# A change to a kernel

A Trainium2 kernel in Tile. Each change is traced through the code before it is run; then its result is given, and at the end why.

## The inputs

From the reference program:

~~~python
D_MODEL = 2048
BATCH = 1
SEQ = 512
DEPTH = 1
PLE_DIM = 256
A_HEADS = 16
A_KV_GROUPS = 4
A_REP = A_HEADS // A_KV_GROUPS
HEAD_DIM = 64
A_WIDTH = A_HEADS * HEAD_DIM
A_KV_WIDTH = A_KV_GROUPS * HEAD_DIM
CMP_LEN = 32
CMP_STRIDE = 16
CMP_RATIO = CMP_LEN // CMP_STRIDE
SEL_BLOCK = 64
SEL_TOP_N = 16
WINDOW = 512
Q_BLOCK = 128
FORCE_BONUS = 1000.0
B_WIDTH = D_MODEL // 2
B_GROUPS = 8
B_GROUP_DIM = B_WIDTH // B_GROUPS
B_CHUNK = 128
N_BRANCHES = 2
NEG = -1e30
EPS = 1e-6
IN_SPLITS = [A_WIDTH,
             6 * A_KV_WIDTH,
             3 * A_HEADS,
             A_WIDTH,
             2 * B_WIDTH,
             B_WIDTH,
             N_BRANCHES * D_MODEL]
IN_WIDTH = int(sum(IN_SPLITS))
SPLIT_IDX = [int(c) for c in np.cumsum(IN_SPLITS)[:-1]]
kernel_name = "hybrid_nsa_gmlp_gated_block"
_drawn_inputs = setup_inputs
def setup_inputs(seed: int = 0) -> dict:
    key = jax.random.key(seed)
    ks = jax.random.split(key, 24)
    f32 = jnp.float32
    nrm = lambda k, shape, sc: jax.random.normal(k, shape, f32) * sc
    L = DEPTH
    return {
        "x": nrm(ks[0], (BATCH, SEQ, D_MODEL), 1.0),
        "p": nrm(ks[1], (DEPTH, BATCH, SEQ, PLE_DIM), 1.0),
        "norm_g": 1.0 + nrm(ks[2], (L, D_MODEL), 0.05),
        "w_in": nrm(ks[3], (L, D_MODEL, IN_WIDTH), D_MODEL ** -0.5),
        "cmp_pe_k": nrm(ks[4], (L, CMP_LEN, HEAD_DIM), 0.1),
        "cmp_w1_k": nrm(ks[5], (L, CMP_LEN, HEAD_DIM, HEAD_DIM), (CMP_LEN * HEAD_DIM) ** -0.5),
        "cmp_w2_k": nrm(ks[6], (L, HEAD_DIM, HEAD_DIM), HEAD_DIM ** -0.5),
        "cmp_pe_v": nrm(ks[7], (L, CMP_LEN, HEAD_DIM), 0.1),
        "cmp_w1_v": nrm(ks[8], (L, CMP_LEN, HEAD_DIM, HEAD_DIM), (CMP_LEN * HEAD_DIM) ** -0.5),
        "cmp_w2_v": nrm(ks[9], (L, HEAD_DIM, HEAD_DIM), HEAD_DIM ** -0.5),
        "ln_v_g": 1.0 + nrm(ks[10], (L, B_WIDTH), 0.05),
        "ln_v_b": nrm(ks[11], (L, B_WIDTH), 0.02),
        "sgu_w": nrm(ks[12], (L, B_GROUPS, B_CHUNK, B_CHUNK), B_CHUNK ** -0.5),
        "sgu_b": 1.0 + nrm(ks[13], (L, B_GROUPS, B_CHUNK), 0.05),
        "w_up_a": nrm(ks[14], (L, A_WIDTH, D_MODEL), A_WIDTH ** -0.5),
        "w_up_b": nrm(ks[15], (L, B_WIDTH, D_MODEL), B_WIDTH ** -0.5),
        "w_out": nrm(ks[16], (L, D_MODEL, D_MODEL), D_MODEL ** -0.5),
        "w_ple": nrm(ks[17], (L, PLE_DIM, D_MODEL), PLE_DIM ** -0.5),
        "w_ple_gate": nrm(ks[18], (L, D_MODEL, D_MODEL), D_MODEL ** -0.5),
        "final_g": 1.0 + nrm(ks[19], (D_MODEL,), 0.05),
    }
def setup_inputs(seed=0):
    import zlib
    import numpy as np
    out = dict(_drawn_inputs(seed))
    spreads = {}
    factors = {'norm_g': 2.693,
     'cmp_pe_k': 8.0,
     'cmp_w1_k': 4.451,
     'cmp_w2_k': 4.421,
     'cmp_pe_v': 21.044,
     'ln_v_g': 8.0,
     'ln_v_b': 33.621,
     'sgu_b': 6.026}
    for name, (base, spread) in spreads.items():
        noise = np.random.default_rng([zlib.crc32(name.encode()), seed]).standard_normal(out[name].shape)
        drawn = base * np.exp(spread * noise) if base else spread * noise
        out[name] = __import__('jax').numpy.asarray(drawn.astype(out[name].dtype))
    for name, factor in factors.items():
        out[name] = (out[name] * factor).astype(out[name].dtype)
    return out
~~~

## The kernel

This version passes the check below. Parts that the changes do not touch are left out, as marked.

~~~python
import math
from collections import deque
from contextlib import ExitStack
from functools import partial
import numpy as np
import concourse.bass as bass
import concourse.tile as tile
from concourse import mybir
from concourse._compat import with_exitstack
from concourse.masks import make_identity
F32 = mybir.dt.float32
F32R = mybir.dt.float32r
# ... lines 13 to 19 left out
D = 2048
TT = S // P
KT = D // P
# ... lines 23 to 84 left out
def kernel_body(ctx: ExitStack, tc: tile.TileContext, x, p, norm_g, w_in,
# ... lines 86 to 95 left out
    stream = ctx.enter_context(tc.tile_pool(name="stream", bufs=3))
# ... lines 97 to 110 left out
    edge = ctx.enter_context(tc.tile_pool(name="edge", bufs=1, side="right"))
    steps = edge.tile([P, 56], F32, name="pad_r")
    ob_h = acts.tile([P, 8, S], F32R, name="ob_h")
    ob_l = acts.tile([P, 8, S], F32R, name="ob_l")
    actp = ctx.enter_context(tc.tile_pool(name="actp", bufs=1, side="right"))
# ... lines 116 to 141 left out
    def flush():
        todo = list(deferred)
        deferred.clear()
        for f in todo:
            f()
    def high(hi, src, scale=None):
        if scale is None:
            nc.scalar.copy(hi, src)
        else:
            nc.scalar.mul(hi, src, scale)
    def low(hi, lo, src, scale=None):
        if scale is None:
            nc.vector.tensor_tensor(out=lo, in0=src, in1=hi.bitcast(F32), op=ALU.subtract)
        else:
            nc.vector.scalar_tensor_tensor(out=lo, in0=src, scalar=scale, in1=hi.bitcast(F32),
                                           op0=ALU.mult, op1=ALU.subtract)
    def split(hi, lo, src, scale=None, later=False):
        high(hi, src, scale)
        if later:
# ... lines 161 to 164 left out
    background = deque()
    rings = {"raw": 3, "b11": 4, "b12": 4, "T": 9, "x": 9, "a": 9, "c": 9}
    ring_loads = {tag: [] for tag in rings}
    last_sub, before, spots = [], [], {}
# ... lines 169 to 192 left out
    def add_job(job):
# ... lines 194 to 197 left out
        if job.kind == "S":
            half, c2 = job.kt // 2, job.c2
            ld = {}
            if job.sums:
                for p, j in products(job):
                    c, k = {"1": (job.c0, 0), "2": (job.c0, half), "3": (c2, half)}.get(p, (0, 0))
# ... lines 204 to 208 left out
            if job.reload:
                first = [("b11", 0), ("b12", 0)] + [(t, j) for j in range(1, half // 2) for t in ("b12", "b11")]
                for tag, j in first + [(t, j) for t in ("b22", "b11'", "b21") for j in range(half // 2)]:
                    c, k = (job.c0, c2)[tag[2] == "2"], half * (tag[1] == "2") + 2 * j
# ... lines 213 to 219 left out
            groups = [[(tag, j) for j in range(half // 2) for tag in tags] for tags in
# ... lines 221 to 223 left out
            for group in groups:
                for tag, j in group:
                    c, k = (job.c0, c2)[tag[2] == "2"], half * (tag[1] == "2") + 2 * j
# ... lines 227 to 245 left out
    raw, parts = {}, {}
# ... lines 247 to 249 left out
    def load_to(i):
        while state["loads"] <= min(i, len(loads) - 1):
            tag, src, n, cols = loads[state["loads"]]
            if tag == "raw":
                t = stream.tile([P, n, cols], F32, tag="raw", name="raw")
# ... lines 255 to 267 left out
            if tag == "T":
                nc.gpsimd.dma_start(t, wide_weights(jobs[-1], "b11", 4 + state["T"]), accum_op=ALU.add)
# ... lines 270 to 319 left out
    def split_to(i, more=1, lows=True):
# ... lines 321 to 347 left out
        while state["low"] <= min(i, state["high"] - 1):
# ... lines 349 to 369 left out
            if job.wide is not None and k == "6":
                nc.gpsimd.dma_start(raw[ld["b12", n]], wide_weights(job, "b21", n), accum_op=ALU.add)
# ... lines 372 to 380 left out
    def slow_one():
        if slow:
            if state["step"] is not None:
                i = state["step"] = (state["step"] + 1) % 16
                nc.scalar.copy(steps[:, i:i + 1], eps_t)
                nc.gpsimd.tensor_copy(steps[:, 16 + i:17 + i], steps[:, i:i + 1])
            slow.popleft()()
    def pop():
# ... lines 389 to 393 left out
        while state["due"] >= 1:
            state["due"] -= 1
            if background:
                background.popleft()()
# ... lines 398 to 442 left out
    def gemm():
        si = 0
        for job in jobs:
# ... lines 446 to 448 left out
            if job.kind == "S":
                sets = {}
                quad["spare"] = {"o": "g", "g": "o", "s": "o", "t": "o"}[job.banks[0]]
                half = job.kt // 2
# ... lines 453 to 559 left out
    def run_behind():
        todo = list(lows_behind)
        lows_behind.clear()
# ... lines 563 to 577 left out
    def h_chunk(c, temps, homes):
# ... lines 579 to 612 left out
        return [partial(whole, "b", hi_t), partial(whole, "a", lo_t), s1, s2, s3, s4]
# ... lines 614 to 621 left out
    def final_kv(t, c, o, src):
        if o is None:
# ... lines 624 to 626 left out
            nc.scalar.copy(o, src)
        b = 0 if c else 1
        kv_rows[b, t] = o
        split(vt[:, b, t, :, 0:HD], vt[:, b, t, :, HD:], o[:, 256:].rearrange("p (g d) -> p g d", g=GROUPS), later=True)
        if t == 3 and not b or b and t == 1:
            later(partial(turn_k, b, t // 2))
        if t == 3:
            later(lambda: deferred.append(partial(turn_k, b, b)))
    def turn_k(b, hf):
        ps = bank("o", "ps_kt")
# ... lines 637 to 641 left out
        for a in range(2):
            for e in range(2):
                nc.scalar.copy(ob_h[rows[e], kk(b, 2 * a + e), sl], ps[rows[e], a * 256:a * 256 + 256])
        def lows():
# ... lines 646 to 650 left out
            if not b and not hf:
                deferred.append(partial(twin_keys, 0))
# ... lines 653 to 660 left out
    def evac_vcg(ps):
        for t in range(TT):
            nc.scalar.copy(vc_rows["t"][:, t], ps[t][:, :256])
        behind.append(lambda: evac_gates(ps))
    def evac_gates(ps):
        for t in range(TT):
            nc.scalar.activation(gates[:, t], ps[t][:, 256:304], AF.Tanh, scale=0.5)
        deferred.append(lambda: nc.vector.tensor_scalar(
            out=gates.rearrange("p t c -> p (t c)"), in0=gates.rearrange("p t c -> p (t c)"), scalar1=1.0, scalar2=0.5,
            op0=ALU.add, op1=ALU.mult))
    def turn_vc(a):
        ps = bank("s", "ps_vct")
# ... lines 673 to 675 left out
    qs, held = {}, []
    def evac_q(ft):
        def f(ps):
            pair = ring((0, 3, 2)[ft % 3], F32R)
            for hh in range(2):
# ... lines 681 to 686 left out
                (held if state["slot"] in ((2, 3), (4, 3)) else deferred).append(partial(low, q[a], q[b], ps[a], sc))
# ... lines 688 to 696 left out
    def evac_za(ft):
        def f(ps):
            halves = [slice(a, a + 256) for a in (256, 0) if (ft, a) in half_done]
            if halves:
                t = tmp_pool["p"].tile([P, S], F32, tag=tmp_pool["tag"], name="zt", bufs=tmp_pool["n"])
            else:
                t = o32[:, ft]
                half_done.update(((ft, 0), (ft, 256)))
            nc.scalar.activation(t, ps, AF.Tanh, scale=0.5)
            def gate():
                nc.vector.scalar_tensor_tensor(out=t, in0=t, scalar=1.0, in1=ps, op0=ALU.add, op1=ALU.mult)
                for sl in halves:
                    nc.gpsimd.tensor_tensor(out=o32[:, ft, sl], in0=o32[:, ft, sl], in1=t[:, sl], op=ALU.mult)
                if len(halves) == 1:
                    a = 256 - halves[0].start
                    nc.gpsimd.tensor_copy(o32[:, ft, a:a + 256], t[:, a:a + 256])
                    half_done.add((ft, a))
                if halves:
                    o32_complete(ft, len(halves))
            deferred.append(gate)
        return f
    xs, ys = ("g", "g", "s", "s"), ("t", "t", "o", "o")
    zs = "t", "t", "g", "g"
    tok = None
    def evac_c(which, a):
        def f(ps):
            th, tl = (tok[:, :, which, i] for i in range(2))
            src = ps.rearrange("p (n o e) -> p e o n", n=NCMP, o=8)
            halves = slice(0, 64), slice(64, 128)
            part = [(halves[e], halves[r], 2 * a + r, e) for r in range(2) for e in range(2)]
            for dst, srow, g, e in part:
                nc.scalar.copy(th[dst, :, g, :NCMP], src[srow, e])
            def rest(i):
                for dst, srow, g, e in part[2 * i:2 * i + 2]:
                    nc.vector.tensor_tensor(out=tl[dst, :, g, :NCMP], in0=src[srow, e],
                                            in1=th[dst, :, g, :NCMP].bitcast(F32), op=ALU.subtract)
                if not i:
                    lows_behind.append(partial(rest, 1))
            lows_behind.append(partial(rest, 0))
        return f
    pl_in, ple_t = {}, {}
    dram = ctx.enter_context(tc.tile_pool(name="dram", bufs=1, space=bass.MemoryType.DRAM))
    spill = dram.tile([S, D], F32, name="spill")
    o32_dram = dram.tile([P, 8, S], F32, name="o32_d")
    hsum_dram = {p: dram.tile([P, 8, S], F32R, name="hsum" + p) for p in "563"}
    oa_dram = dram.tile([P, 7, 2, 4, 256], F32R, name="oa_d")
    ob_dram = dram.tile([P, 7, 2, 4, 256], F32R, name="ob_d")
    up_sums = [{p: dram.tile([P, 4, 512], F32, name=f"t{p}{i}") for p in "5674"} for i in range(2)]
    h3_dram = dram.tile([P, 8, S], F32R, name="h3_d")
    out_sums = [{p: dram.tile([P, 8, 512], F32, name=f"o{p}{i}") for p in "5674"} for i in range(2)]
    gate_sums = dram.tile([P, 8, 2, 512], F32, name="g7")
    ws_dram = dram.tile([P, 8, P], F32, name="ws_d")
    def evac_ple(cg):
        def f(ps):
# ... lines 751 to 759 stand in the diff
    for cg in range(4):
        job = Job(f"pl{cg}", "N", w_ple, 512 * cg, 512, 2, lambda k: (pl_in["h"][:, k], pl_in["l"][:, k]),
                  evac_ple(cg), (xs, ys)[cg % 2])
        if cg == 0:
            job.per_load = 1
        add_job(job)
    def kc_job(a):
        add_job(Job(f"kc{a}", "T", w_in, C_KV + 128 * a, 128, KT, h_act, evac_c(0, a)))
    kc_job(0)
    add_job(Job("vcg", "N", w_in, ((slice(0, 256), C_KV + 256), (slice(256, 304), C_G)), 304, KT, h_act, evac_vcg,
                ("o", "o", "t", "t")))
    kc_job(1)
    def q_job(ft):
        add_job(Job(f"q{ft}", "T", w_in, C_Q + 128 * ft, 128, KT, h_act, evac_q(ft)))
    def z_job(ft):
        add_job(Job(f"za{ft}", "T", w_in, C_ZA + 128 * ft, 128, KT, h_act, evac_za(ft)))
    phase_b_units = 16 * 14
    u_dram, vn_dram, zb_dram = (dram.tile([S, 1024], F32, name=n) for n in ("u_d", "vn_d", "zb_d"))
    mix = {}
    def block(t, c):
        return slice(t * P, t * P + P), slice(c, c + 512)
    def later(f):
        deferred.append(lambda: deferred.append(f))
    def part_act(p, k, t):
        sl = slice(t * P, t * P + P)
        if p in "124":
            k, sl = k + 8 * (p != "1"), slice(t * P + 256 * (p == "4"), t * P + 256 * (p == "4") + P)
            return act_h(k, sl), act_l(k, sl)
        if p == "7":
            sl = slice(t * P + 256, t * P + 256 + P)
            return act_h(k, sl), act_l(k, sl)
        return sum_part(p, k, sl), sum_part(p, k, slice(t * P + 256, t * P + 256 + P))
    def kv_act(p, k, t):
        if p != "7":
            return part_act(p, k, t)
        return tuple(ob_h[:, k, t * P + o:t * P + o + P] for o in (0, 256))
    def evac_quad(final, place=None, tiles=True, then=None, negate=False):
        keep = {}
        def e(p, ps):
            if p in "156":
                tag, pool, bufs = {"1": ("s1", quad["pool"], 2), "5": ("hi", stream, 4), "6": ("lo", stream, 3)}[p]
                keep[p] = [pool.tile([P, 512], F32, tag=tag, name="keep" + p, bufs=bufs) for _ in range(2)]
                for t in range(2):
                    nc.scalar.copy(keep[p][t], ps[t])
                if then:
                    then(p, keep[p][1])
            elif p in "372":
                other, row, c = {"3": ("6", 0, 512), "7": ("5", 2, 512), "2": ("1", 0, 0)}[p]
                for t in range(2):
                    o = keep[other][t]
                    if place:
                        o = place(row + t, c)
                        if negate and c:
                            nc.vector.scalar_tensor_tensor(out=o, in0=ps[t], scalar=-1.0, in1=keep[other][t],
                                                           op0=ALU.mult, op1=ALU.subtract)
                        else:
                            nc.vector.tensor_tensor(out=o, in0=ps[t], in1=keep[other][t], op=ALU.add)
                        if final:
                            later(lambda o=o: final(o, o))
                        continue
                    if then and p == "7":
                        copy = quad["pool"].tile([P, 512], F32, tag="s1", name="copy7", bufs=2)
                        nc.scalar.copy(copy, ps[t])
                        def rest(o=o, t=t, copy=copy):
                            nc.vector.tensor_tensor(out=o, in0=copy, in1=o, op=ALU.add)
                            later(lambda: final(row + t, c, o, o))
                        deferred.append(rest)
                        continue
                    nc.vector.tensor_tensor(out=o, in0=ps[t], in1=o, op=ALU.add)
                    later(lambda o=o, t=t: final(row + t, c, o, o))
                if then:
                    then(p, keep[other][1])
            else:
                for t in range(2):
                    if place:
                        (final or nc.scalar.copy)(place(2 + t, 0), ps[t])
# ... lines 836 to 850 left out
    def final_u(t, c, o, src):
        nc.scalar.activation(o, src, AF.Gelu_apprx_tanh)
        later(lambda: nc.gpsimd.dma_start(u_dram[block(t, c)], o))
    def u_then(p, o):
        if p not in "12":
            return
        nc.scalar.copy(small[:, 73:74], eps_t)
# ... lines 858 to 867 left out
    def final_vn(t, c, o, src):
        nc.scalar.activation(o, src, AF.Gelu_apprx_tanh)
        def rest():
            nc.vector.bn_stats(bst[:, t, c // 512], o)
            nc.gpsimd.dma_start(vn_dram[block(t, c)], o)
        later(rest)
    def final_zb(t, c, o, src):
        g = mix["pool"].tile([P, 512], F32, tag="v", name="g", bufs=2)
        nc.scalar.activation(g, src, AF.Tanh, scale=0.5)
        def rest():
            nc.vector.scalar_tensor_tensor(out=o, in0=g, scalar=1.0, in1=src, op0=ALU.add, op1=ALU.mult)
            nc.gpsimd.dma_start(zb_dram[block(t, c)], o)
        deferred.append(rest)
# ... lines 881 to 886 left out
    gate_dram = [dram.tile([S, D], F32, name=f"gate{n}") for n in range(2)]
# ... lines 888 to 892 left out
    for q, (c, n) in enumerate(((0, 0), (0, 1), (1024, 0), (1024, 1))):
        add_job(Job(f"m{q}", "S", w_in, C_M + D * n + c, 512, KT, part_act, evac_quad(final_gate(n, c)),
# ... lines 895 to 908 left out
    def gate_a(cg, t):
        o = parts_of["h"][cg][:, t]
        nc.vector.scalar_tensor_tensor(out=o, in0=parts_of["l"][cg][:, t], scalar=1.0, in1=o,
                                       op0=ALU.add, op1=ALU.mult)
    def final_up(i):
        def f(t, c, o, src):
            g, m = (parts_of[n][2 * i + c // 512] for n in "lh")
            nc.vector.scalar_tensor_tensor(out=g[:, t], in0=g[:, t], scalar=1.0, in1=src, op0=ALU.add, op1=ALU.mult)
            if not c:
                f = lambda: add(m[:, t], m[:, t], g[:, t])
                for _ in range(i * (1 + t // 2)):
                    f = partial(deferred.append, f)
                deferred.append(f)
            elif t % 2:
                nc.gpsimd.dma_start(m[:, t - 1:t + 1], g[:, t - 1:t + 1], accum_op=ALU.add)
        return f
    for i in range(2):
        add_job(Job(f"ua{i}", "S", w_up_a, 1024 * i, 512, 8, slot_act(oa_slot), evac_quad(None, lambda t, c, i=i: place_up_a(t, 1024 * i + c), negate=True),
                    (("o", "t", "s"), ("g", "t", "s"))[i]))
    for i in range(2):
        add_job(Job(f"ub{i}", "S", w_up_b, 1024 * i, 512, 8, slot_act(ob_slot), evac_quad(final_up(i), tiles=False),
                    (("o", "t", "s"), ("g", "t", "s"))[i], sums=up_sums[i]))
    x_tiles = {}
    x2_dram = dram.tile([S, D], F32, name="x2_d")
    x2t_dram = dram.tile([P, 2, 4, S], F32R, name="x2t_d")
    s3x_dram = dram.tile([P, 2, 8, 256], F32R, name="s3x_d")
    def add_x(cg, t, src):
        o = x_tiles[cg][t]
        nc.vector.tensor_tensor(out=o, in0=o, in1=src, op=ALU.add if cg in (0, 3) else ALU.subtract)
    def evac_out(p, ps):
        added = {"1": 0, "2": 0, "7": 2, "4": 2, "6": 2}.get(p)
        negated = {"1": 0, "7": 2, "5": 2, "3": 0}.get(p)
        for t in range(2 if negated is not None else 0):
            o = stream.tile([P, 512], F32, tag="hi", name="term", bufs=4)
            nc.scalar.mul(o, ps[t], -1.0)
            nc.gpsimd.dma_start(x2_dram[block(negated + t, 512)], o, accum_op=ALU.add)
        for t in range(2 if added is not None else 0):
            add_x(0, added + t, ps[t])
        if p == "4":
            later(lambda: store_x2(0))
    add_job(Job("wo0", "S", w_out, 0, 512, KT, part_act, evac_out, ("t", "g", "s", "o"), order=LATE, bank_of=LATE_BANK,
                sums=out_sums[0]))
    add_job(Job("wo2", "S", w_out, 1536, 512, KT, part_act,
                evac_quad(lambda t, c, o, src: add_x(2 if c else 3, t, src), tiles=False), ("o", "t", "s"), c2=1024,
                sums=out_sums[1]))
    f_tiles, x2_tiles, sg_tiles = {}, {}, {}
    ss = small[:, 48:64].rearrange("p (t c) -> p t c", t=TT)
    def place(tag, dtype):
        return actp.tile([P, 4, S], dtype, tag=tag, name="p_" + tag)
    homes = {}
    def home(p, c):
        return homes[p, c].rearrange("p a s -> p (a s)").rearrange("p (h k s) -> p h k s", h=2, k=4)
    def gate_act(p, k, t):
        sl = slice(t * P, t * P + P)
        return tuple(home(p, k // 4)[:, i, k % 4, sl] for i in range(2))
    row_tiles = {}
    def wide_rows(name):
# ... lines 966 to 974 stand in the diff
            return wide_rows(n + q)[:, t]
        def tanh():
# ... lines 977 to 989 stand in the diff
                tag, pool, n = ("s1", quad["pool"], 2) if p == "6" and cb else ("lo", stream, 3) if p == "6" else ("hi", stream, 4)
                o = keeps[p, cb, t] = pool.tile([P, 512], F32, tag=tag, name="keep" + p, bufs=n)
                nc.scalar.copy(o, ps[t])
            return
        if p in "137":
            q, other = {"1": "a2", "3": "b6", "7": "c5"}[p]
# ... lines 996 to 1002 stand in the diff
    def finish_last(t, cb, ps):
        cols = slice(512 * cb, 512 * cb + 512)
        x2, ple = (wide_rows(n)[:, t, cols] for n in ("xd", "pled"))
        sg = stream.tile([P, 512], F32, tag="hi", name="sg", bufs=4)
        nc.scalar.activation(sg, ps, AF.Tanh, scale=0.5)
        def add_on():
            ple_add(x2, ple, sg)
            nc.scalar.activation(sg, x2, AF.Square, scale=D ** -0.5, accum_out=ss[:, 2 + t, 2 * cb:2 * cb + 1])
        if cb:
            add_on()
        else:
            deferred.append(add_on)
    rest = small[:, 64:68]
    half_power = small[:, 76:78]
    nc.gpsimd.memset(half_power, -0.5)
    def mean_to(t, n):
        r = rest[:, t:t + n]
        nc.vector.tensor_reduce(out=r, in_=ss[:, t:t + n, 0:2], axis=AX.X, op=ALU.add)
        nc.vector.tensor_scalar(out=r, in0=r, scalar1=EPS, scalar2=None, op0=ALU.add)
    def root(o):
        nc.gpsimd.tensor_tensor(out=o, in0=o, in1=half_power[:, :o.shape[1]], op=ALU.pow)
    def put_row(t, half):
        o, r = wide_rows("x" + "ab"[half])[:, t], rest[:, t:t + 1]
        if half:
            nc.vector.scalar_tensor_tensor(out=o, in0=o, scalar=r, in1=f_tiles["fg"][:, 1024:], op0=ALU.mult, op1=ALU.mult)
        else:
            nc.scalar.mul(o, o, r)
        nc.sync.dma_start(out[t * P:t * P + P, 1024 * half:1024 * half + 1024], o)
    def weigh_rows(q, t, cols=slice(1024)):
        sl = wide_rows("x" + q)[:, t, cols]
        g = 1024 * quads[q][1]
        nc.vector.tensor_tensor(out=sl, in0=sl, in1=f_tiles["fg"][:, g:g + cols.stop], op=ALU.mult)
    def end_row(ps, t):
        row = 2 + t
        rs = rest[:, row:row + 1]
        mean_to(row, 1)
        finish_last(t, 1, ps)
        last, second = t == 1, slice(512, 1024)
        xc, xd = wide_rows("xc")[:, t], wide_rows("xd")[:, t]
        o = stream.tile([P, 512], F32, tag="lo", name="weighed", bufs=3) if last else xd[:, second]
        if last:
            nc.vector.tensor_tensor(out=o, in0=xd[:, second], in1=f_tiles["fg"][:, second], op=ALU.mult)
        nc.vector.tensor_tensor(out=rs, in0=rs, in1=ss[:, row, 2:3], op=ALU.add)
        root(rs)
        def place(c, n):
            return out[row * P:row * P + P, c:c + n]
        if last:
            nc.scalar.mul(xd[:, :512], xd[:, :512], rs)
            nc.scalar.dma_start(place(0, 512), xd[:, :512])
        def finish(o, c):
            if last:
                nc.vector.tensor_scalar(out=o, in0=o, scalar1=rs, scalar2=None, op0=ALU.mult)
            else:
                g = f_tiles["fg"][:, c:c + o.shape[1]]
                nc.vector.scalar_tensor_tensor(out=o, in0=o, scalar=rs, in1=g, op0=ALU.mult, op1=ALU.mult)
            nc.sync.dma_start(place(c, o.shape[1]), o)
        if last:
            finish(xc, 1024)
            finish(o, 512)
# ... lines 1062 to 1068 stand in the diff
    run = gemm()
    with tc.tile_pool(name="xin", bufs=4, side="right") as xin:
        xt = [xin.tile([P, D], F32, tag="xt", name=f"xt{t}") for t in range(TT)]
        pl_in["out"] = xin.tile([P, 4, TT, 512], F32, name="ple", bufs=1)
        p_nat = xin.tile([P, TT, 256], F32, name="p_nat", bufs=1)
        pl_in["h"], pl_in["l"] = ob_h[:, 0:2], ob_l[:, 0:2]
        sq = ob_h[:, 4:8].rearrange("p f t -> p (f t)")
        g_row = xin.tile([P, P], F32, name="g_row", bufs=1)
        nc.gpsimd.memset(g_row, 0.0)
        g_col = xin.tile([P, KT], F32, name="g_col", bufs=1)
        st = xin.tile([P, TT, 2], F32, name="st", bufs=1)
        order = xin.tile([P, 1], F32, name="order", bufs=1)
        nc.sync.dma_start(p_nat, p.rearrange("(t p) c -> p t c", p=P))
        nc.gpsimd.dma_start(g_row[:KT], norm_g.rearrange("(k p) -> k p", p=P))
        load_to(2)
        for t in range(TT):
            nc.sync.dma_start(xt[t], x[t * P:t * P + P])
            if t in (1, 2):
                load_to(2 + t)
        spin = bank("o", "ps_spin")
        def keep_busy(n):
            for _ in range(n):
                nc.tensor.matmul(spin[:, :P], ident, ident, start=True, stop=True)
        def stats(t):
            nc.scalar.activation(sq, xt[t], AF.Square, accum_out=st[:, t, 0:1])
            nc.scalar.activation(st[:, t, 1:2], st[:, t, 0:1], AF.Sqrt, bias=eps_t, scale=1.0 / D)
        def scale(t):
            nc.vector.reciprocal(st[:, t, 0:1], st[:, t, 1:2])
            nc.vector.tensor_scalar(out=xt[t], in0=xt[t], scalar1=st[:, t, 0:1], scalar2=None, op0=ALU.mult)
        banks = {}
        def turn(k):
            b = banks[k] = bank("ssggssttoossttoo"[k], "ps_x")
            for t in range(TT):
                nc.tensor.transpose(b[:, t * P:t * P + P], xt[t][:, k * P:k * P + P], ident)
        def turned(k):
            split(act_h(k), act_l(k), banks[k], g_col[:, k:k + 1])
        keep_busy(8)
        state["more"] = 0
        for j in range(2):
            b = bank("t", "ps_p")
            for t in range(TT):
                nc.tensor.transpose(b[:, t * P:t * P + P], p_nat[:, t, j * P:j * P + P], ident)
            if j == 0:
                for t in range(2):
                    nc.vector.tensor_copy(pl_in["h"][:, j, t * P:t * P + P], b[:, t * P:t * P + P])
                split_to(j, 0)
                nc.scalar.copy(pl_in["h"][:, j, 2 * P:], b[:, 2 * P:])
                low(pl_in["h"][:, j], pl_in["l"][:, j], b)
            else:
                split(pl_in["h"][:, j], pl_in["l"][:, j], b)
                split_to(j, 0)
# ... lines 1120 to 1160 left out
    quad["ring"] = ph_r.enter_context(tc.tile_pool(name="ring", bufs=1))
    def weight_sum(job, q, p, first, second):
        ks = slice(2 * q, 2 * q + 2)
        o = job.sums[p][:, ks]
        def of(name):
            if name in job.sums:
                return job.sums[name][:, ks]
            return weights(job, ks.start + job.kt // 2 * (name[1] == "2"), 2, job.c2 if name[2] == "2" else job.c0)
        return [lambda: nc.gpsimd.dma_start(o, of(first)),
                lambda: nc.gpsimd.dma_start(o, of(second), accum_op=ALU.add)]
    slow.extend(lambda r=slice(t * P, t * P + P): nc.gpsimd.dma_start(x2_dram[r, 512:1024], x[r, 512:1024]) for t in range(TT))
    summed = [j for j in jobs if j.sums]
    for group in (summed[0:2], summed[2:3], summed[3:4]):
        for p, first, second in (("5", "b12", "b11"), ("7", "b22", "b12"), ("6", "7", "b11"), ("4", "6", "b21")):
            chains = [weight_sum(job, q, p, first, second) for job in group for q in range(job.kt // 4)]
            for step in range(2):
                slow.extend(c[step] for c in chains)
    gate_parts = [("b22", "b12", u) for u in range(8)]
    for n in range(2):
        slow.extend(lambda i=i, u=q[2], name=q[n], kw={"accum_op": ALU.add} if n else {}:
# ... lines 1181 to 1196 left out
    with tc.tile_pool(name="cmp", bufs=1) as cmp:
# ... lines 1198 to 1219 left out
        for c in range(4):
            background.extend(h_chunk(c, lambda: [o32[:, i].rearrange("p (a t) -> p a t", a=2) for i in range(4)],
                                      {"5": ob_h, "6": ob_l, "3": vt_flat}))
            if c == 1:
                background.extend(lambda n=n, c=c: split(*(w1t[i][n][:, :, c.start // 8 ^ n] for i in "hl"), w1r[n][:, c])
                                  for n in range(2) for c in (slice(0, 8), slice(8, 16)))
        background.append(lambda: [state.update(pops=0.5), background.extend(
            stores["3"] + stores["6"])])
        for _ in range(5):
            background.popleft()()
# ... lines 1230 to 1233 left out
        for n in range(2):
            src = b[:, n * NCMP:(n + 1) * NCMP].rearrange("p (s o e) -> p e o s", s=2, o=8)
            for e, rows in enumerate((slice(0, 64), slice(64, 128))):
                h, l = (tok[rows, :, n, i, 0, NCMP:] for i in range(2))
                high(h, src[rows, e])
                deferred.append(partial(low, h, l, src[rows, e]))
# ... lines 1240 to 1253 left out
        for n, (rows, other) in enumerate(sides):
            for m in range(8):
# ... lines 1256 to 1260 left out
                if m == 7:
                    nc.tensor.matmul(hid[n][:, :2 * width], wh, both, start=False, stop=True)
                    nc.scalar.copy(moved_b[rows], hid[n][other, :2 * width])
                    nc.scalar.copy(moved_a[rows], hid[n][rows, width:2 * width])
                if m % 4 == 3:
                    fill(1)
        quad["b12"].append(partial(ring, 2, F32))
# ... lines 1268 to 1279 left out
        nc.scalar.activation(t, y, AF.Tanh, scale=0.5)
        nc.vector.scalar_tensor_tensor(out=y, in0=t, scalar=1.0, in1=y, op0=ALU.add, op1=ALU.mult)
        for r in range(4):
            nc.vector.tensor_scalar(out=h[:, :, r], in0=y, scalar1=0.5, scalar2=None, op0=ALU.mult)
# ... lines 1284 to 1301 left out
    quad["pool"] = ph_x.enter_context(tc.tile_pool(name="quad0", bufs=1))
    load_next()
    finish("kv")
    assert not background
# ... lines 1306 to 1324 left out
    slots = []
# ... lines 1326 to 1329 left out
    def scores(s):
# ... lines 1331 to 1347 left out
        for hh, o in enumerate(outs):
            h = 2 * ft + hh
            pt = att.tile([P, S], F32, tag="prob", name="prob", bufs=6)
            for j in range(len(br)):
                nc.vector.tensor_tensor_reduce(
                    out=pt[:, j * n:j * n + n], in0=o[:, j], in1=b0[:, 512 - n:], scale=-SLOPE[h], scalar=3.0e38,
                    op0=ALU.add, op1=ALU.min, accum_out=st[:, 0, j, hh:hh + 1])
            pts.append(pt)
        def exps():
            for hh in range(2):
                for j in range(len(br)):
                    sl = pts[hh][:, j * n:j * n + n]
                    nc.scalar.activation(sl, sl, AF.Exp, bias=st[:, 0, j, hh:hh + 1], scale=-1.0,
                                         accum_out=st[:, 1, j, hh:hh + 1])
# ... lines 1362 to 1364 left out
    def weigh(s):
# ... lines 1366 to 1369 left out
        for hh in range(2):
            for j in range(nb):
                sl = pts[hh][:, j * n:j * n + n]
                gate = 16 * (1 + br[j]) + 2 * ft + hh
                nc.vector.tensor_scalar(out=sl, in0=sl, scalar1=st[:, 1, j, hh:hh + 1],
                                        scalar2=gates[:, i, gate:gate + 1], op0=ALU.mult, op1=ALU.mult)
# ... lines 1376 to 1386 left out
    def transpose_probs(s, bi):
# ... lines 1388 to 1399 left out
        split(hi[:, :w], lo[:, :w], b[:, :w], later=True)
# ... lines 1401 to 1417 left out
    def fold(ft, hf):
# ... lines 1419 to 1424 left out
        nc.scalar.copy(t[0:64], o[64:128, :, 0])
        nc.scalar.copy(t[64:128], o[0:64, :, 1])
        def add():
# ... lines 1428 to 1430 left out
            if gated:
                nc.gpsimd.tensor_tensor(out=dst, in0=dst, in1=tf, op=ALU.mult)
# ... lines 1433 to 1437 left out
    def cmp_scores(g, a):
# ... lines 1439 to 1445 left out
        nc.scalar.copy(t[halves[a], 0], b[halves[1 - a]])
        if a:
            nc.scalar.copy(t[halves[a], 1], b[halves[a]])
        deferred.append(partial(add, t[halves[a], 0], t[halves[a], 0], t[halves[a], 1] if a else b[halves[a]]))
# ... lines 1450 to 1457 left out
    def cmp_softmax(g):
# ... lines 1459 to 1463 left out
        nc.scalar.copy(c, b.rearrange("p (i r n) -> p i r n", i=TT, r=4))
# ... lines 1465 to 1475 left out
    def cmp_weigh(g):
# ... lines 1477 to 1479 left out
        nc.vector.tensor_tensor(out=st[:, 1], in0=st[:, 0], in1=gates[:, :, 4 * g:4 * g + 4], op=ALU.mult)
        nc.gpsimd.tensor_tensor(out=c, in0=c, in1=st[:, 1].unsqueeze(3).to_broadcast([P, TT, 4, NCMP]), op=ALU.mult)
        nc.gpsimd.tensor_tensor(out=c[:, 0], in0=c[:, 0], in1=cm.unsqueeze(1).to_broadcast([P, 4, NCMP]), op=ALU.mult)
    def cmp_transpose(g):
# ... lines 1484 to 1488 left out
        nc.scalar.copy(t, b)
# ... lines 1490 to 1494 left out
    def cmp_values(ft):
# ... lines 1496 to 1499 left out
        nc.scalar.copy(t, b)
# ... lines 1501 to 1508 left out
    for f, u in zip((partial(cmp_scores, a=0), partial(cmp_scores, a=1), cmp_softmax), (3, 1, 4)):
# ... lines 1510 to 1518 left out
    for s in range(n + 3):
# ... lines 1520 to 1556 left out
        for at, e in enumerate(events):
# ... lines 1558 to 1560 left out
            if e[0] not in off_pe:
# ... lines 1562 to 1564 left out
                lent.clear()
# ... lines 1566 to 1568 left out
        if s % 6 == 5:
            for f in held:
                f()
            held.clear()
# ... lines 1573 to 1576 left out
    quad["pool"] = ph_q.enter_context(tc.tile_pool(name="quad", bufs=1))
# ... lines 1578 to 1597 left out
    def put_steps(w, c, dst, scale, negated=False):
        def put(n, tags, places, sl=slice(0, 512)):
            def f():
# ... lines 1601 to 1607 left out
                def rest():
# ... lines 1609 to 1612 left out
                deferred.append(rest)
# ... lines 1614 to 1618 left out
        def sums_24():
            f1, f2 = w["1"], w["2"]
            for o, x in ((f1, f2[:, hi_t]), (f2, f2[:, lo_t])):
                if negated:
                    nc.vector.scalar_tensor_tensor(out=o[:, lo_t], in0=x, scalar=-1.0, in1=f1[:, lo_t],
                                                   op0=ALU.mult, op1=ALU.subtract)
# ... lines 1625 to 1627 left out
    def oa_chunk(c):
# ... lines 1629 to 1634 left out
        return ([load] + 5 * [nothing] + [put("2", ("g0", "g1"), (5, 6))] + 3 * [nothing]
                + [put("1", ("g0",), (0,), lo_t), sums_13, sums_24, put("1", ("g1",), (2, 4)), nothing, put("2", ("g0",), (3, 1))])
    def nothing():
# ... lines 1638 to 1640 left out
    def merged_sums():
# ... lines 1642 to 1644 left out
        def parts(hi, lo, src, scale=None):
            high(hi, src, scale)
            deferred.append(lambda: low(hi, lo, src, scale))
        def whole(k, b, scale):
# ... lines 1649 to 1651 left out
            nc.scalar.mul(wholes[c][:, :, k % 2], b.rearrange("p (h t) -> p h t", h=2), scale)
        def first(k, b, scale):
            o = wholes[(k - 8) // 2][:, 1, k % 2]
            deferred.append(lambda: nc.vector.scalar_tensor_tensor(out=o, in0=b[:, hi_t], scalar=scale, in1=o,
                                                                   op0=ALU.mult, op1=ALU.subtract))
# ... lines 1657 to 1670 left out
        def parts_of_sum(p, at, scale=None):
# ... lines 1672 to 1676 left out
        for c in range(4):
            for f, piece in ((second, 9 + c),
                             (parts_of_sum("6", 3, -1.0), 10 + c), (parts_of_sum("5", 2), 14 + c), (fourth, 18 + c),
                             (parts_of_sum("3", 2), 20 + c)):
                plan[piece].append(partial(f, c))
# ... lines 1682 to 1705 left out
    for hf in range(2):
# ... lines 1707 to 1709 left out
        nc.vector.tensor_tensor(out=ws[hf], in0=b.rearrange("p (g t) -> p g t", g=4),
                                in1=tri.unsqueeze(1).to_broadcast([P, 4, P]), op=ALU.mult)
        nc.gpsimd.dma_start(ws_dram[:, 4 * hf:4 * hf + 4], ws[hf])
        fill(4)
    for c in range(4):
        background.extend(oa_chunk(c))
# ... lines 1716 to 1719 left out
    assert not background
    finish("zb")
    assert not background
    def aggregate():
# ... lines 1724 to 1727 left out
        nc.vector.scalar_tensor_tensor(out=shift, in0=mv[:, :, 0], scalar=-1.0, in1=sd, op0=ALU.mult, op1=ALU.mult)
    def group(g, both):
# ... lines 1730 to 1742 left out
        def second():
            grab("z", zb_dram, "g1", 1)
            w["h"] = mix["pool"].tile([P, TT, P], F32R, tag="v", name="mix_h", bufs=2)
            nc.scalar.copy(w["h"], w["v"])
# ... lines 1747 to 1751 left out
        def affine():
            w["p"] = stream.tile([P, 2, P], F32R, tag="hi", name="mix_p", bufs=4)
            nc.scalar.copy(w["p"][:, 0], w["w"])
            for i, op in enumerate((ALU.mult, ALU.add)):
                nc.vector.tensor_tensor(out=w["v"], in0=w["v"], in1=w["n"][:, i].unsqueeze(1).to_broadcast([P, TT, P]), op=op)
            nc.vector.tensor_tensor(out=w["p"][:, 1], in0=w["w"], in1=w["p"][:, 0].bitcast(F32), op=ALU.subtract)
        def spatial():
# ... lines 1759 to 1761 left out
            def gate():
                u, z = (w[n].rearrange("p t c -> p (t c)") for n in "uz")
                nc.vector.scalar_tensor_tensor(out=u, in0=b, scalar=sgu_bt[:, g:g + 1], in1=u, op0=ALU.add, op1=ALU.mult)
                nc.vector.tensor_tensor(out=u, in0=u, in1=z, op=ALU.mult)
            deferred.append(gate)
        def turn():
# ... lines 1768 to 1770 left out
            def keep():
# ... lines 1772 to 1775 left out
                nc.scalar.mul(o, b, 0.5)
            deferred.append(keep)
        return [first, slow_one, nothing, slow_one, normal, nothing if g < 4 else slow_one, affine, second,
                slow_one, nothing, spatial, slow_one, nothing, turn]
    def group_pair(c):
# ... lines 1781 to 1785 left out
        return (group(c, both) + group(c + 4, both) + [nothing, put("2", ("g0", "g1"), (5, 6)), nothing, nothing,
                put("1", ("v",), (0,), lo_t), sums_13, sums_put, nothing, put("2", ("g1",), (3, 1)), nothing])
    background.append(aggregate)
    for c in range(4):
        background.extend(group_pair(c))
# ... lines 1791 to 1799 left out
    load_oa, load_ob = partial(load_slot, oa_slot, oa_dram), partial(load_slot, ob_slot, ob_dram)
# ... lines 1801 to 1808 left out
    assert not background and not slow
# ... lines 1810 to 1819 left out
    def gates_a(cgs):
        background.extend(lambda cg=cg, t=t: gate_a(cg, t) for cg in cgs for t in range(TT))
# ... lines 1822 to 1834 left out
    assert not background
# ... lines 1836 to 1843 left out
    def turn_merged(i, banks, fills, each):
        fills = list(fills)
        for cg in (2 * i + 1, 2 * i):
# ... lines 1847 to 1849 left out
            for j in (0, 2):
# ... lines 1851 to 1864 left out
                for e, b in enumerate(pair):
                    begin = len(deferred)
                    split(act_h(k + e, sl), act_l(k + e, sl), b[:, sl], scale, later=True)
                    begin = begin if e else len(deferred)
                    each(k + e, b, scale)
                    if i and cg % 2:
                        again = deferred[begin:]
                        deferred[begin:] = [partial(deferred.extend, again)]
                fill(fills.pop(0))
    finish("ub0")
    assert not background
# ... lines 1876 to 1880 left out
    background.extend(sevens)
# ... lines 1882 to 1892 left out
    def turn_x2(cg, banks, units, each=None):
        for j in (0, 2):
# ... lines 1895 to 1901 left out
            for i, b in enumerate(pair):
                nc.scalar.copy(w[:, i], b)
# ... lines 1904 to 1933 left out
    def sum_6(c):
        a = whole[0, c]
        o = a[:, :, hi_t]
        nc.vector.scalar_tensor_tensor(out=o, in0=o, scalar=-1.0, in1=a[:, :, lo_t], op0=ALU.mult, op1=ALU.subtract)
        parts_at("6", c, o)
    def sum_3(c):
        o = whole[0, c][:, :, hi_t]
        nc.vector.scalar_tensor_tensor(out=o, in0=o, scalar=-1.0, in1=whole[1, c][:, :, lo_t], op0=ALU.mult, op1=ALU.subtract)
        parts_at("3", c, o)
    def tasks(f, *cs):
        background.extend(partial(f, c) for c in cs)
    load_x(0, new_x())
    background.extend(plan)
# ... lines 1947 to 1949 left out
    assert not background
# ... lines 1951 to 1971 left out
    assert not background
# ... lines 1973 to 1976 left out
    def load_rows(q, tag, t):
        top, half = quads[q]
        row_tiles[tag + q] = t
        for i in range(2):
            r, c = slice((2 * top + i) * P, (2 * top + i) * P + P), slice(1024 * half, 1024 * half + 1024)
            nc.gpsimd.dma_start(wide_rows(tag + q)[:, i], (x2_dram if tag == "x" else spill)[r, c])
    def last_quarter():
        store_x2(3)
        def each(j, pair):
            for i, b in enumerate(pair):
                for p, t in (("2", lo_t), ("4", hi_t)):
                    v = home(p, 1)
                    split(v[:, 0, j + i], v[:, 1, j + i], b[:, t], later=True)
        turn_x2(3, "os", (4, 4), each)
    def tail_parts(pair):
        pg.tails.extend((ob_h[:, 2 * j:2 * j + 2], ring(j, F32R)) for j in pair)
        ld = subs[-1][3]
        background.extend(lambda j=j: parts_later(*pg.tails[j], raw[ld["b12", 2 * j + 1]]) for j in pair)
    def open_spot(tag, *tiles):
        for t in tiles:
            spots.setdefault(tag, deque()).extend(t[:, i:i + 2] for i in range(0, t.shape[1], 2))
        load_next()
    def at_unit(n):
        if n == 0:
            open_spot("x", new_x())
        if n == 2:
            homes["2", 1], homes["4", 1] = place("h1", F32R), place("l1", F32R)
            homes["5", 1], homes["6", 1] = place("h2", F32R), place("l2", F32R)
            homes["3", 1], homes["7", 1] = place("h3", F32R), place("l3", F32R)
            last_quarter()
            return 2
        if n == 5:
            open_spot("x", new_s4(1, F32))
            for f in (third_sum, sum_5, sum_6, sum_3):
                tasks(f, 2, 3)
            homes["7", 0] = ob_l[:, 0:4]
            for i in range(2):
                nc.gpsimd.dma_start(home("7", 0)[:, i], s3x_dram[:, i, 0:4])
        if n == 8:
            open_spot("T", place("h0", F32))
        if n == 11:
            load_rows("a", "x", new_x())
            open_spot("T", new_s4(1, F32))
        if n == 14:
            assert not background
            open_spot("a", *(ring(i, F32) for i in range(4)))
            row_tiles["sga"] = place("h1", F32)
        if n == 16:
            load_rows("a", "ple", place("l0", F32))
        if n == 24:
            fg = f_tiles["fg"] = place("h1", F32).rearrange("p a s -> p (a s)")
            nc.gpsimd.dma_start(fg, bass.AP(tensor=final_g.tensor, offset=final_g.offset, ap=[[0, P], [1, D]]))
        if n == 26:
            row_tiles["sgb"] = place("h2", F32)
        if n in (28, 30):
            weigh_rows("a", n // 2 % 2)
        if n == 31:
            load_rows("b", "ple", place("l0", F32))
        if n in (32, 35, 41, 44):
            tail_parts(((n - 30) // 4,))
        if n in (32, 34):
            open_spot("c", ring(2 + n // 34, F32))
        if n == 36:
            load_rows("b", "x", new_s4(0, F32))
        if n == 38:
            open_spot("c", ob_h[:, 4:8].bitcast(F32))
        if n == 41:
            load_rows("c", "x", place("h3", F32))
# ... lines 2045 to 2066 stand in the diff
    ph_r.close()
_INS = ["x", "p", "norm_g", "w_in", "cmp_pe_k", "cmp_w1_k", "cmp_w2_k", "cmp_pe_v", "cmp_w1_v", "cmp_w2_v",
        "ln_v_g", "ln_v_b", "sgu_w", "sgu_b", "w_up_a", "w_up_b", "w_out", "w_ple", "w_ple_gate", "final_g"]
_OUTS = [((1, 512, 2048), "float32")]
def kernel(**inputs):
    import concourse.bacc as _bacc
    from concourse.bass_utils import run_bass_kernel_spmd as _run
    nc = _bacc.Bacc("TRN2", target_bir_lowering=False, num_devices=1)
    arrays, args = {}, []
    for name in _INS:
        a = np.ascontiguousarray(inputs[name])
        arrays[f"in_{name}_dram"] = a
        args.append(nc.dram_tensor(f"in_{name}_dram", a.shape, mybir.dt.from_np(a.dtype), kind="ExternalInput").ap())
    for i, (shape, dtype) in enumerate(_OUTS):
        dt = mybir.dt.from_np(np.dtype(dtype))
        args.append(nc.dram_tensor(f"out_{i}_dram", shape, dt, kind="ExternalOutput").ap())
    with tile.TileContext(nc) as tc:
        kernel_body(tc, *args)
    r = _run(nc, [arrays], core_ids=[0])
    return r.results[0]["out_0_dram"]
~~~

## The check

Each version is built for the chip and then run in the instruction-level simulator with its race detector on. The run must end, and the outputs must be finite and agree with the reference within bounds. A version can fail by a data race, a semaphore race, a deadlock, NaN or inf, wrong values, a read of memory that it has not written, or a refusal by the build. The simulator fills memory that was never written with NaN and refuses most reads of bytes that still belong to an earlier tile. Tile gives a tile its slot at its first write; tiles of one tag take their slots in the order in which the code first writes them, while other ready work may be reordered; a deadlock over slots is found when the kernel is built.

## Change 1, to the kernel above

~~~diff
--- before.py
+++ after.py
@@ -751,9 +751,9 @@
             o = pl_in["out"][:, cg]
             for t in ((0, 1, 2, 3), (2, 3, 0, 1))[cg % 4 == 2]:
                 if "dddd dddd aaaa adad".split()[cg][t] == "a":
-                    nc.scalar.copy(o[:, t], ps[t])
+                    nc.scalar.mul(o[:, t], ps[t], 0.5)
                 else:
-                    nc.vector.tensor_copy(o[:, t], ps[t])
+                    nc.vector.tensor_scalar(out=o[:, t], in0=ps[t], scalar1=0.5, scalar2=None, op0=ALU.mult)
         return f
     def spilled(cg):
         return spill[:, 512 * cg:512 * cg + 512].rearrange("(t p) c -> p t c", p=P)
@@ -966,9 +966,9 @@
         return row_tiles[name].rearrange("p a s -> p (a s)").rearrange("p (t c) -> p t c", t=2)
     def ple_add(x2, ple, sg):
         nc.vector.scalar_tensor_tensor(out=sg, in0=sg, scalar=1.0, in1=ple, op0=ALU.add, op1=ALU.mult)
-        nc.vector.scalar_tensor_tensor(out=x2, in0=sg, scalar=0.5, in1=x2, op0=ALU.mult, op1=ALU.add)
+        nc.vector.tensor_tensor(out=x2, in0=sg, in1=x2, op=ALU.add)
     quads = {"a": (0, 0), "b": (0, 1), "c": (1, 1), "d": (1, 0)}
-    keeps = {}
+    keeps, squares = {}, []
     def finish_rows(q):
         top, half = quads[q]
         def of(n, t):
@@ -977,13 +977,17 @@
             for t in range(2):
                 nc.scalar.activation(of("sg", t), of("sg", t), AF.Tanh, scale=-0.5 if half else 0.5)
         def squares(t):
-            nc.scalar.activation(of("sg", t), of("x", t), AF.Square, scale=D ** -0.5, accum_out=ss[:, 2 * top + t, half:half + 1])
+            nc.scalar.activation(of("sg" if q == "a" else "ple", t), of("x", t), AF.Square, scale=D ** -0.5, accum_out=ss[:, 2 * top + t, half:half + 1])
         def times(t):
             nc.vector.scalar_tensor_tensor(out=of("sg", t), in0=of("sg", t), scalar=1.0, in1=of("ple", t), op0=ALU.add, op1=ALU.mult)
+            if q != "a":
+                nc.gpsimd.dma_start(of("x", t), of("sg", t), accum_op=ALU.add)
         def add_on(t):
-            nc.vector.scalar_tensor_tensor(out=of("x", t), in0=of("sg", t), scalar=0.5, in1=of("x", t), op0=ALU.mult, op1=ALU.add)
-            later(lambda: squares(t))
-        return [tanh] + [partial(f, t) for t in range(2) for f in (times, add_on)]
+            nc.vector.tensor_tensor(out=of("x", t), in0=of("sg", t), in1=of("x", t), op=ALU.add)
+            later(partial(squares, t))
+        if q == "a":
+            return [nothing] * 4 + [tanh] + [partial(f, t) for t in range(2) for f in (times, add_on)]
+        return [tanh] + [partial(f, t) for f in (times, squares) for t in range(2)]
     def evac_wide(p, ps, cb):
         if p in "256":
             for t in range(2):
@@ -996,7 +1000,9 @@
             for t in range(2):
                 nc.vector.tensor_tensor(out=wide_rows("sg" + q)[:, t, 512 * cb:512 * cb + 512], in0=ps[t], in1=keeps[other, cb, t], op=ALU.add)
             if cb:
-                background.extend([nothing] * (4 * (q == "a")) + finish_rows(q))
+                steps = finish_rows(q)
+                background.extend(steps if q == "a" else steps[:3])
+                squares.extend(() if q == "a" else steps[3:])
             return
         for t in range(2):
             finish_last(t, 0, ps[t])
@@ -1062,7 +1068,6 @@
         else:
             for o, c in ((xd[:, :512], 0), (xc, 1024), (o, 512)):
                 background.append(partial(finish, o, c))
-            background.extend(partial(put_row, t, 1) for t in range(2))
     pg = Job("pg", "S", w_ple_gate, 0, 512, KT, gate_act, evac_wide, (("o", "s"), ("t", "g")), order=WIDE, bank_of=WIDE_BANK, wide=gate_sums)
     pg.tail, pg.tails = end_row, []
     add_job(pg)
@@ -2045,22 +2050,26 @@
         if n == 43:
             load_rows("c", "ple", place("l2", F32))
         if n == 45:
+            row_tiles["sgc"] = place("h2", F32)
+        if n == 46:
+            background.extend(squares)
+            squares.clear()
+        if n == 48:
+            mean_to(0, 2)
+            root(rest[:, 0:2])
             load_rows("d", "x", place("l0", F32))
-            row_tiles["sgc"] = place("h2", F32)
-        if n == 47:
-            mean_to(0, 2)
-        if n == 48:
-            root(rest[:, 0:2])
             load_rows("d", "ple", place("l3", F32))
-        if n in (49, 51):
-            put_row(n // 51, 0)
+        if n in (49, 50):
+            put_row(n % 2, 0)
+        if n == 51:
+            put_row(0, 1)
         return 1
     n = 0
     while n < 52:
         step = at_unit(n)
         fill(4 if step == 1 else 0)
         n += step
-    background.extend(partial(weigh_rows, q, 1, slice(n)) for q, n in (("d", 512), ("c", 1024)))
+    background.extend([partial(weigh_rows, "d", 1, slice(512)), partial(put_row, 1, 1), nothing, nothing, *squares, partial(weigh_rows, "c", 1)])
     finish("pg")
     probe(nc, [bank(b, "ps_z") for b in "ot"], ob_h, f_tiles["fg"], ident)
     ph_q.close()
~~~

### Trace

1. Hunks in order.
- `evac_ple`: both evacuations now scale by 0.5 on the way from PSUM into `pl_in["out"]`.
- `ple_add`: the factor 0.5 goes; a plain add remains. `keeps, squares = {}, []` adds a list.
- `finish_rows`: for b and c an accumulating DMA adds `sg` into `x`, and the Square output goes to `ple`. For a the vector add stays. The returned step lists change.
- `evac_wide`: b and c put three steps in `background` and two in `squares`.
- `end_row`: two background `put_row` calls are removed.
- `at_unit`: squares are queued at 46; mean, root and the d loads (tags l0, l3) come at 48; `put_row` at 49 to 51.
- Loop end: a longer background list.

2. Does the halving agree everywhere? `spill` now holds ple/2. The sigmoid is (1+tanh(z/2))/2, so (1+tanh)·(ple/2) is the same product. The a path forms it in `times` and adds without a factor; `ple_add` does the same; the b and c DMA adds `sg` unscaled. Printed readers of `spill` go through `load_rows(..., "ple", ...)`: a at 16, b at 31, c at 43, d at 48. All four end in one of those forms. The operations read one PSUM input with an immediate and write fp32 SBUF, which VectorE and ScalarE may do.

3. Do the names resolve? In `finish_rows`, `def squares(t)` is local and hides the list; `partial(squares, t)` takes the function. `evac_wide` only calls `squares.extend`, so it reaches the outer list. Its `steps` is local, so the pad tile `steps` that `slow_one` uses is not disturbed. `nothing` was already used from `evac_wide`.

4. Slices of the step list for b: `[tanh, times0, times1, squares0, squares1]`. `steps[:3]` is the tanh and both products; `steps[3:]` is both squares. For a: four nothings, tanh, times0, add_on0, times1, add_on1, which is the old sequence, with squares through `later`.

5. Is the accumulating DMA legal and ordered? `nc.gpsimd.dma_start(of("x", t), of("sg", t), accum_op=ALU.add)` is SBUF to SBUF, fp32, [128, 1024] on both sides. The Trainium skill's DMA page ties accumulation to the GpSimd path, and this is that queue. It also warns that another accumulate's or a plain DMA's write to the destination is lost if it lands between an accumulate's read and its write, so the two must be ordered. The other accesses to `x` are the load in `load_rows`, the Square read, and `put_row` or `weigh_rows`. All are tile accesses whose semaphores Tile generates, and in code order load precedes `times`, which precedes Square. `final_up` has the same form, `dma_start(m[...], g[...], accum_op=ALU.add)`. The destination names each element once.

6. Does the new Square output spoil live data? It writes `ple`, after `times(t)` read that same half. For b, `ple` is l0, loaded at 31; for c it is l2, loaded at 43. Nothing printed reads those again. `sgb` in h2 is last read by the DMA of `times`. Before, its last use was a Square emitted later still, so h2's passage to `sgc` at 45 is not later in emission than before.

7. Does l0 change hands too early? x of d takes `place("l0", F32)`, moved from 45 to 48. The b squares still write old l0, and are queued at 46. If a square were emitted after the d load's first write, that load would have to wait for it, and the build could deadlock over the slot. Trip 46 ends with `fill(4)`, trip 47 with another, so eight units pass for two squares. The pop body is partly left out (`state["due"]`); one pop per four units already gives the two that are needed. Around it the queue holds at most the piece from `tail_parts` at 44, if that is not gone, and c steps only if they arrived. The same margin serves `mean_to(0, 2)` at 48, which reads ss[:, 0:2, 0:2]: column 0 from a, column 1 from the b squares.

8. Is the b list filled by 46? The passing code called `mean_to(0, 2)` at 47, after five b background steps and two deferral stages. So b's evacuation with `cb` set lies well before; with three steps needed now, it does by 46. If any c steps were there too, their squares follow their own `times` in the FIFO.

9. Outputs, by hand: n=49 gives `put_row(1, 0)`, n=50 gives `put_row(0, 0)`, n=51 gives `put_row(0, 1)`, and the final list has `put_row(1, 1)`. Each top row half is written once. `root(rest[:, 0:2])` at 48 precedes all four. For half 0, weighing came at 28 (t 0) and 30 (t 1). For half 1, `put_row` multiplies by `fg[:, 1024:]` itself. The calls removed from `end_row` are thus replaced.

10. Final list: weigh d, put_row(1,1), two nothings, c square 0, c square 1, weigh c. Is `*squares` filled when it is expanded? The old list's `weigh_rows("c", 1)` came behind c's add_on only if c's last evacuation ran inside the loop; otherwise the old version would weigh unfinished rows. So the list has both c squares. Squares precede weighing, so the unweighted x is squared. `weigh_rows("c", 1)` defaults to `slice(1024)`, giving fg 1024:2048, as before.

11. Are the c squares emitted before `end_row(ps, 0)`? `mean_to(2, 1)` reads ss[:, 2, 0:2], whose column 1 is c square 0. It is fifth in the list; before, it came through the c steps themselves. If the tail were to arrive after four pops, that read would be of an unwritten or stale value. The gemm tail and the pop rate are left out. Evidence on the rate: in the old `end_row(0)`, five items were queued to be taken during the last row, and here only three. `weigh_rows("c", 1)` must also come before `end_row(ps, 1)`. The printed lines show no shortage, but they do not close it; this is the open place.

12. `mean_to(row, 1)` sums columns 0:2, and column 2 is added afterwards from `finish_last(t, 1)`; that is unchanged. d's load at 48 precedes `finish_last` with cb 0, since it reads `xd` and `pled`, and `pled` already loaded at 48 in the passing code.

13. Weighing: algebra, names, slots and DMA ordering close. The riskiest new access is the read of ss column 1 by `mean_to`, closed for the top rows by the queueing at 46 with two `fill(4)` calls before 48; for the bottom rows it rests on pops during `finish("pg")`. Ranked faults are only that possible one, as NaN or wrong values. A pass is forecast.

Verdict before the run: it passes the check (chance of passing: 77 in 100).

### Result

The version passed the check. It also gave the right result on a Trainium2 chip.

## Why change 1 passed

A near version deadlocked:

~~~text
DeadlockException: Deadlock detected!
Tile raw_13273 (needed by I-13274, InstDMACopy from kernel.py::265) is waiting for a slot of tag 'raw' (without tag= or offset=, a tile's tag is its name) of pool 'stream' (bufs=3); all of that tag's slots are held by raw_12943, raw_12945, raw_12947.
Tile p_h1_13138 (needed by I-13139, InstDMACopy from kernel.py::2033) is waiting for a slot of tag 'h1' of pool 'actp' (bufs=1); all of that tag's slots are held by p_h1_12949.
If the tiles on a line above must be live at the same time, raise bufs= for their tag or give some of them another tag.
  line 2092, in kernel: with tile.TileContext(nc) as tc:
~~~

From that version to this one:

~~~diff
--- before.py
+++ after.py
@@ -1003,5 +1003,5 @@
                 steps = finish_rows(q)
                 background.extend(steps if q == "a" else steps[:3])
-                squares.extend(steps[3:])
+                squares.extend(() if q == "a" else steps[3:])
             return
         for t in range(2):
~~~

The easiest place to break is the list `squares`, which goes into `background` at `n == 46` and, for what is added later, after the loop. For quarter a, `finish_rows` returns nine steps: four `nothing`, `tanh`, then `times` and `add_on` for each of two rows. All nine go into `background` at once, and `squares.extend(() if q == "a" else steps[3:])` adds nothing more.

The near version wrote `squares.extend(steps[3:])`. For a, that slice is one `nothing`, `tanh`, two `times` and two `add_on`, so these would be emitted again from 46 on. They use `row_tiles["sga"] = place("h1", F32)`. At 24, `f_tiles["fg"] = place("h1", F32)` asks for the single `h1` slot and fills it by DMA.

The message matches: `p_h1_13138`, needed by a DMA copy, waits for the slot held by `p_h1_12949`. Line 2033, counted from the hunk header, is the DMA into `fg`, so the waiting tile is `fg`, and the holder is `sga`, the `h1` tile placed before it. The old tile cannot be released until its late accesses, which stand after the write that waits. `raw_13273` is likely caught behind the same cycle.

The rule comes from the message and the pool: with `bufs=1`, a tile's last access must not stand, through data or in an engine's order, behind work that waits for its successor's first write. Without the guard the a rows would also be added twice (not run).

The trace in hindsight. The forecast was right. Step 5's list of the accesses to `x` is incomplete: `end_row` also scales and stores `xc` through `finish(xc, 1024)` or its queued form, which Tile orders as well. Steps 8 and 10, with the list slices in step 4, bear on the pass: b's and c's squares are queued in time; a's steps run once by the guard. Step 4 gave a's sequence but did not test the guard `() if q == "a"`, which the near version shows to be necessary; the second use of `sga` after 24, which a missing guard would make, went unexamined. The counts recheck: eight units over trips 46 and 47, nine a steps, five items in the old `end_row` list against three, and `put_row` at 49, 50 and 51 plus one at the end. Steps 7 and 11 rested on a pop rate in left-out lines, and steps 8 and 10 on an inference from the old schedule. The result settles the doubt in step 11: the c squares came in time.

To carry over. When a list of steps is split into a part run now and a part queued for later, slice it by hand for every caller, and check that no late step that touches a tile of a `bufs=1` tag stands, through data or in an engine's order, behind work that waits for the first write of that tile's successor.
